# A change to a kernel

A Trainium2 kernel in Tile. Each change is traced through the code before it is run; then its result is given, and at the end why.

## The inputs

From the reference program:

~~~python
D_MODEL = 1024
BATCH = 1
SEQ = 1024
DEPTH = 2
SB_HEADS = 8
SB_HEAD_DIM = 64
SB_WIDTH = SB_HEADS * SB_HEAD_DIM
RET_HEADS = 4
RET_HEAD_DIM = 128
RET_WIDTH = RET_HEADS * RET_HEAD_DIM
EVEN_IN = 3 * SB_WIDTH + 4 * RET_WIDTH
GLA_HEADS = 4
GLA_DK = 128
GLA_DV = 256
GLA_K_WIDTH = GLA_HEADS * GLA_DK
GLA_V_WIDTH = GLA_HEADS * GLA_DV
GLA_GATE_RANK = 16
GLA_GATE_TAU = 16.0
ODD_IN = 2 * GLA_K_WIDTH + 2 * GLA_V_WIDTH + GLA_GATE_RANK
D_FF = 2816
CONV_WIDTH = 3
Q_BLOCK = 128
RET_CHUNK = 128
GLA_CHUNK = 64
ROPE_BASE = 10000.0
EPS = 1e-6
N_EVEN = (DEPTH + 1) // 2
N_ODD = DEPTH // 2
kernel_name = "hybrid_stickbreak_retention_gla_convffn"
_drawn_inputs = setup_inputs
def setup_inputs(seed: int = 0) -> dict:
    key = jax.random.key(seed)
    ks = jax.random.split(key, 20)
    f32 = jnp.float32
    def nrm(k, shape, scale):
        return jax.random.normal(k, shape, f32) * scale
    return {
        'x': nrm(ks[0], (BATCH, SEQ, D_MODEL), 1.0),
        'mix_norm_g': 1.0 + nrm(ks[1], (DEPTH, D_MODEL), 0.02),
        'even_w_in': nrm(ks[2], (N_EVEN, D_MODEL, EVEN_IN), D_MODEL ** -0.5),
        'sb_q_gain': 1.0 + nrm(ks[3], (N_EVEN, SB_HEAD_DIM), 0.02),
        'sb_k_gain': 1.0 + nrm(ks[4], (N_EVEN, SB_HEAD_DIM), 0.02),
        'ret_out_gain': 1.0 + nrm(ks[5], (N_EVEN, RET_HEAD_DIM), 0.02),
        'even_w_out': nrm(ks[6], (N_EVEN, SB_WIDTH + RET_WIDTH, D_MODEL), (SB_WIDTH + RET_WIDTH) ** -0.5),
        'odd_w_in': nrm(ks[7], (N_ODD, D_MODEL, ODD_IN), D_MODEL ** -0.5),
        'gla_w_alpha': nrm(ks[8], (N_ODD, GLA_GATE_RANK, GLA_K_WIDTH), GLA_GATE_RANK ** -0.5),
        'gla_b_alpha': nrm(ks[9], (N_ODD, GLA_K_WIDTH), 0.1),
        'gla_out_gain': 1.0 + nrm(ks[10], (N_ODD, GLA_DV), 0.02),
        'odd_w_out': nrm(ks[11], (N_ODD, GLA_V_WIDTH, D_MODEL), GLA_V_WIDTH ** -0.5),
        'ffn_norm_g': 1.0 + nrm(ks[12], (DEPTH, D_MODEL), 0.02),
        'ffn_w_up': nrm(ks[13], (DEPTH, D_MODEL, 2 * D_FF), D_MODEL ** -0.5),
        'ffn_conv_w': nrm(ks[14], (DEPTH, CONV_WIDTH, D_FF), CONV_WIDTH ** -0.5),
        'ffn_conv_b': nrm(ks[15], (DEPTH, D_FF), 0.01),
        'ffn_w_down': nrm(ks[16], (DEPTH, D_FF, D_MODEL), D_FF ** -0.5),
    }
def setup_inputs(seed=0):
    import zlib
    import numpy as np
    out = dict(_drawn_inputs(seed))
    spreads = {}
    factors = {'sb_q_gain': 8.0,
     'sb_k_gain': 8.0,
     'ret_out_gain': 4.598,
     'gla_b_alpha': 2.909,
     'gla_out_gain': 6.198,
     'ffn_norm_g': 2.784,
     'ffn_conv_b': 7.837}
    for name, (base, spread) in spreads.items():
        noise = np.random.default_rng([zlib.crc32(name.encode()), seed]).standard_normal(out[name].shape)
        drawn = base * np.exp(spread * noise) if base else spread * noise
        out[name] = __import__('jax').numpy.asarray(drawn.astype(out[name].dtype))
    for name, factor in factors.items():
        out[name] = (out[name] * factor).astype(out[name].dtype)
    return out
~~~

## The kernel

This version passes the check below. Parts that the changes do not touch are left out, as marked.

~~~python
import contextlib
import functools
import itertools
import numpy as np
import concourse.bass as bass
import concourse.tile as tile
from concourse import mybir
F32 = mybir.dt.float32
F32R = mybir.dt.float32r
BF16 = mybir.dt.bfloat16
AF = mybir.ActivationFunctionType
ALU = mybir.AluOpType
PSUM = bass.MemoryType.PSUM
P = 128
T = 1024
D = 1024
NC = 8
NF = 22
EPS = 1e-6
HALVES = (slice(0, 512), slice(512, 1024))
# ... lines 21 to 33 left out
class Trunk:
# ... lines 35 to 39 left out
    def pj(self, name, tag="pj"):
# ... lines 41 to 50 left out
    def load_weight(self, src, cols=D):
        parts = []
        for o in range(0, cols, 512):
            n = min(512, cols - o)
            raw = self.wp.tile([P, 512], F32, tag="wr", name="wr", bufs=6)[:, :n]
            self.nc.sync.dma_start(raw, src[:, o:o + n])
            parts.append(raw)
        return parts
    def operand(self, x, engine=None):
        nc = self.nc
        n = x.shape[1]
        hi = self.wp.tile([P, 512], F32R, tag="wh", name="wh", bufs=6)[:, :n]
        self.last_hi = nc.scalar.copy(hi, x).ins
        lo = self.wp.tile([P, 512], F32R, tag="wl", name="wl", bufs=6)[:, :n]
        self.last_lo = (engine or nc.gpsimd).tensor_tensor(lo, x, hi.bitcast(F32), op=ALU.subtract).ins
        return hi, lo
    def split_weight(self, src, cols=D):
        return [self.operand(raw) for raw in self.load_weight(src, cols)]
    def unit(self, ps, ops, half, c, m=P, last=NC - 1):
# ... lines 70 to 72 left out
        hi, lo = ops[c // per]
# ... lines 74 to 77 left out
    def begin(self, gen):
        if gen is not None:
            wait = next(gen, None)
            if wait is not None:
                self.pending.append([wait, gen])
# ... lines 83 to 92 left out
    def split_parts(self, srcs, ops):
        for raw in [r for src in srcs for r in self.load_weight(src)]:
            ops.append(self.operand(raw, self.split_engine))
            yield
    def work(self, units, then=None):
        for (srcs, body), after in zip(units, [u[0] for u in units[1:]] + [then]):
# ... lines 99 to 107 left out
            for i, _ in enumerate(body(ops)):
# ... lines 109 to 118 left out
    def project(self, src, evac, tag="pj"):
        def body(ops):
            for half in range(2):
                ps = self.pj("pj", tag)
                for c in range(NC):
                    self.unit(ps, ops, half, c)
                    if c == NC - 1:
                        self.begin(evac(half, ps))
                    yield
        return [src], body
    def unit_tok(self, o, ws, tb, c, start):
        nc = self.nc
        hi, lo = ws[c // 2]
        w = slice((c % 2) * 256, (c % 2 + 1) * 256)
        t = slice(tb * P, (tb + 1) * P)
# ... lines 134 to 136 left out
    def project_tok(self, srcs, evac, tags=()):
        def body(ws):
            for tp in range(4):
                ps = self.pj("pv", tags[tp] if tp < len(tags) else "pj")
                for k in range(2):
                    for c in range(NC):
                        self.unit_tok(ps[:, k * 256:(k + 1) * 256], ws, 2 * tp + k, c, c == 0)
                        if k == 1 and c == NC - 1:
                            self.begin(evac(tp, ps))
                        if c % 2:
                            yield
        return srcs, body
    def project_tok_chunks(self, ws, evac):
        pss = [self.psum.tile([P, 512], F32, tag=t, name="pv", bufs=2) for t in ("pj", "pj", "z", "z")]
        for c in range(NC):
            for tb in range(NC):
                self.unit_tok(pss[tb // 2][:, tb % 2 * 256:(tb % 2 + 1) * 256], ws, tb, c, c == 0 and tb % 2 == 0)
        for tp, ps in enumerate(pss):
            self.begin(evac(tp, ps))
    def mean(self, name, x, hi, lo):
        nc = self.nc
        nc.scalar.copy(hi, x)
        nc.vector.tensor_tensor(lo, x, hi.bitcast(F32), op=ALU.subtract)
        ps = self.stat(name)
        nc.tensor.matmul(ps, self.ones_r, hi, start=True, stop=False)
        nc.tensor.matmul(ps, self.ones_r, lo, start=False, stop=True)
        return ps
    def rsqrt(self, out, mean, tmp, k=1.0):
        nc = self.nc
        nc.scalar.activation(out, mean, AF.Ln, scale=k, bias=self.eps)
        self.last_exp = nc.scalar.activation(out, out, AF.Exp, scale=-0.5).ins
        nc.vector.scalar_tensor_tensor(tmp, mean, EPS / k, out, op0=ALU.add, op1=ALU.mult)
        nc.vector.scalar_tensor_tensor(tmp, tmp, -0.5 * k, out, op0=ALU.mult, op1=ALU.mult)
        nc.vector.scalar_tensor_tensor(out, tmp, 1.5, out, op0=ALU.add, op1=ALU.mult)
    def norm_begin(self, pool, bufs=1, tags=("ssum0", "ssum1", "nsq")):
        self.np_, self.nbufs, self.ntag, self.ntmp = pool, bufs, tags[2], None
        self.ssum = [pool.tile([P, 512], F32, tag=t, name="ssum", bufs=bufs if tags[0] == tags[1] else 1)
                     for t in tags[:2]]
        self.first_sq = [True, True]
    def square_sum(self, h, on_pool=False, add_on_pool=False, halves=(0, 1)):
        nc = self.nc
        add = (nc.gpsimd if add_on_pool else nc.vector).tensor_tensor
        for i in halves:
            s, ssum = HALVES[i], self.ssum[i]
            if self.first_sq[i]:
                nc.scalar.activation(ssum, h[:, s], AF.Square)
                self.first_sq[i] = False
                continue
            if self.ntmp is None:
                sq = self.np_.tile([P, 512], F32, tag=self.ntag, name="nsq", bufs=self.nbufs)
# ... lines 187 to 193 left out
            add(ssum, ssum, sq, op=ALU.add)
    def norm_chunk(self, c, h, gi):
# ... lines 196 to 199 left out
        hi, lo = [self.xs.tile([P, T], F32R, tag="xs", name=n, bufs=16) for n in ("xhi", "xlo")]
        for s in HALVES if c == 0 else (slice(0, T),):
            nc.scalar.activation(hi[:, s], h[:, s], AF.Copy, scale=g)
            nc.vector.scalar_tensor_tensor(lo[:, s], h[:, s], g, hi[:, s].bitcast(F32), op0=ALU.mult, op1=ALU.subtract)
        self.xhi.append(hi)
        self.xlo.append(lo)
    def norm_half(self, c, h, gi, half):
# ... lines 207 to 211 left out
        nc.scalar.activation(self.xhi[c][:, s], h[:, s], AF.Copy, scale=g)
        nc.vector.scalar_tensor_tensor(self.xlo[c][:, s], h[:, s], g, self.xhi[c][:, s].bitcast(F32),
                                       op0=ALU.mult, op1=ALU.subtract)
        self.square_sum(h, add_on_pool=True, halves=(half,))
    def norm_end(self, tok):
        nc = self.nc
        self.rstd = self.cp.tile([P, T], F32, tag="rstd", name="rstd", bufs=1)
        for s, ssum, tag in zip(HALVES, self.ssum, ("st", "O")):
            ps = self.stat("pn", tag)
            nc.tensor.matmul(ps, self.ones_d, ssum, start=True, stop=True)
            tmp = self.np_.tile([P, 512], F32, tag=self.ntag, name="ntmp", bufs=self.nbufs)
            self.rsqrt(self.rstd[:, s], ps, tmp)
        if tok:
            ps = self.stat("pt")
            for tb in range(NC):
                nc.tensor.matmul(ps[:, tb:tb + 1], self.ssum[tb // 4][:, tb % 4 * P:(tb % 4 + 1) * P],
                                 self.ones_d[:, 0:1], start=True, stop=True)
            self.rstd_tok = self.cp.tile([P, NC], F32, tag="rstdt", name="rstdt", bufs=1)
            tmp = self.np_.tile([P, NC], F32, tag="ntmpt", name="ntmpt", bufs=1)
            self.rsqrt(self.rstd_tok, ps[:, :NC], tmp)
    def out_left(self, wsrc, d, get, engine, early):
        nc = self.nc
        raw = {}
        def load(k):
            unit, o = {"11": (d, 0), "12": (d, 512), "21": (d + 4, 0), "22": (d + 4, 512)}[k]
            raw[k] = get(k) if k in ("21", "22") else self.wp.tile([P, 512], F32, tag="wr", name="wr", bufs=6)
            nc.sync.dma_start(raw[k], wsrc[unit][:, o:o + 512])
        def operand(k):
            return self.operand(raw[k], engine)
        def add(o, a, b, op=ALU.subtract):
            nc.gpsimd.tensor_tensor(raw[o], raw[a], raw[b], op=op)
        def sums():
            load("21")
            load("22")
            raw["s2"] = get("s2")
# ... lines 247 to 268 left out
    def out_lefts(self, wsrc, ds, n, engine=None, early=False):
        def get(i):
            def f(k):
                if i == 0 and k != "s2" and engine is None and not early:
                    return self.wp.tile([P, 512], F32, tag="wr", name="wr", bufs=6)
                return self.lg.tile([P, 512], F32, tag="glo" if k == "22" or (i == 0 and k == "21") else "ghi",
                                    name="wr", bufs=3)
            return f
        ops = [self.out_left(wsrc, d, get(i), engine, early) for i, d in enumerate(ds)]
# ... lines 278 to 282 left out
    def out_sum(self, cat, k, c, engine):
# ... lines 284 to 290 left out
        engine.tensor_tensor(o, a, b, op=ALU.subtract)
    def out_hi(self, cat, k, c):
# ... lines 293 to 296 left out
        return self.nc.scalar.copy(self.right[c][k][0], b).ins
    def out_lo(self, cat, k, c, engine):
        i, j = c, c + 4
        b = cat[i if k in (1, 5, 7) else j][:, HALVES[k in (3, 5, 6)]]
        hi, lo = self.right[c][k]
        return engine.tensor_tensor(lo, b, hi.bitcast(F32), op=ALU.subtract).ins
# ... lines 303 to 312 left out
    def out_first(self, cat, res, norm, mm, gate):
# ... lines 314 to 317 left out
        self.slot = {(c, k): o + c for k, o in ((7, 0), (5, 4), (4, 8), (1, 12), (2, 16), (3, 20), (6, 24))
                     for c in range(4)}
# ... lines 320 to 326 left out
        group = self.out_group((0, 1), self.lefts, self.h, res, True)
        H = functools.partial(self.out_hi, cat)
        L = functools.partial(self.out_lo, cat)
        with tc.manual_schedule(engines=self.MANUAL):
            for c in range(4):
                sm(5, c, g)
            next(norm)
            next(norm)
# ... lines 335 to 338 left out
            next(norm)
            for c in range(4):
                L(1, c, g if c == 3 else v)
            for _ in norm:
# ... lines 343 to 346 left out
            next(group)
# ... lines 348 to 365 left out
        return group
    def out_group(self, ds, ops, h, res, part, cs=range(4)):
# ... lines 368 to 370 left out
        begin = {}
# ... lines 372 to 386 left out
        def sums(block, bank, end):
            for p, d in enumerate(ds):
                d, s = d + (4 if block[0] == "2" else 0), HALVES[block[1] == "2"]
                if (block, p) not in begin:
                    begin[block, p] = h[d][:, s] if not part else \
                        self.rr.tile([P, 512], F32, tag="rr", name="rr", bufs=8)
                    nc.sync.dma_start(begin[block, p], res[d][:, s])
                x = begin[block, p]
# ... lines 395 to 417 left out
    def sb_qk(self, pool, begin=None):
# ... lines 419 to 422 left out
        def split(st, s, ts, key):
# ... lines 424 to 427 left out
            for hd in range(2):
# ... lines 429 to 431 left out
                nc.vector.scalar_tensor_tensor(low, st[own], gain[own], t.bitcast(F32), op0=ALU.mult, op1=ALU.subtract)
# ... lines 433 to 435 left out
        def evac(tp, ps):
            if begin and tp > 1:
                e = [begin() for _ in range(2)]
            else:
                e = [pool.tile([P, 512], F32, tag=t, name=t, bufs=2) for t in ("e0", "e1")]
            es[tp] = e[0]
            rt = self.rstd_tok[:, 2 * tp:2 * tp + 2]
            for j in range(2):
                js = slice(j * 256, (j + 1) * 256)
                nc.scalar.activation(e[1][:, js], ps[:, js], AF.Square, scale=rt[:, j:j + 1])
            r = pool.tile([P, 8], F32, tag="r8", name="r8", bufs=4)
            nc.vector.tensor_reduce(r, e[1].rearrange("p (a b) -> p a b", b=64), axis=mybir.AxisListType.X, op=ALU.add)
            rt = rt.unsqueeze(2).broadcast_to([P, 2, 4])
            if begin:
                nc.vector.tensor_scalar(r, r, 1.0 / 64, None, op0=ALU.mult)
                m, r = r, pool.tile([P, 8], F32, tag="r9", name="r9", bufs=4)
                self.rsqrt(r, m, m)
                nc.vector.tensor_tensor(r.rearrange("p (a b) -> p a b", b=4), r.rearrange("p (a b) -> p a b", b=4), rt, op=ALU.mult)
                yield 1
            else:
                nc.vector.tensor_scalar(r, r, 1.0 / 64, EPS, op0=ALU.mult, op1=ALU.add)
                nc.gpsimd.tensor_tensor(r, r, self.mhalf.broadcast_to([P, 8]), op=ALU.pow)
                r3 = r.rearrange("p (a b) -> p a b", b=4)
                nc.gpsimd.tensor_tensor(r3, r3, rt, op=ALU.mult)
                yield W1
            nc.vector.tensor_tensor(e[0].rearrange("p (a b) -> p a b", b=64), ps.rearrange("p (a b) -> p a b", b=64),
                                    r.unsqueeze(2).broadcast_to([P, 8, 64]), op=ALU.mult)
            if tp % 2 == 0:
                return
            s = HALVES[tp // 2]
            yield W2
            for i, ts in enumerate((q, k)):
                st = self.stat("st")
                for j in range(4):
                    o = j % 2 * 256 + i * P
                    nc.tensor.transpose(st[:, j * P:(j + 1) * P], es[tp - 1 + j // 2][:, o:o + P], self.ident)
                split(st, s, ts, i)
                yield W3
        return q, k, evac
    def sb_attend(self, q, k, v, vc, cat, pool):
# ... lines 476 to 502 left out
        def back(w, qb, hd, b, e, end):
            n = e - b
            tp = self.psum.tile([P, 512], F32, tag="T", name="T", bufs=2)
            for j in range(n // P):
                js = slice(j * P, (j + 1) * P)
                nc.tensor.transpose(tp[:, js], w[:, js], self.ident)
            wt = pool.tile([P, 512], F32, tag="wt", name="wt", bufs=2)
            (nc.vector.tensor_copy if hd else nc.scalar.copy)(wt[:, :n], tp[:, :n])
# ... lines 511 to 536 left out
    def ret_rope(self, src, pool):
        nc = self.nc
        rot = self.lp.tile([P, T], F32, tag="L", name="rot", bufs=10)
        def evac(half, ps):
            s = HALVES[half]
            t = pool.tile([P, 512], F32, tag="e0", name="e0", bufs=2)
            u = pool.tile([P, 512], F32, tag="e1", name="e1", bufs=2)
            nc.vector.tensor_tensor(t, ps, self.cos[:, s], op=ALU.mult)
            nc.vector.tensor_tensor(u[0:64], ps[64:128], self.sin[64:128, s], op=ALU.mult)
            nc.vector.tensor_tensor(u[64:128], ps[0:64], self.sin[0:64, s], op=ALU.mult)
            nc.gpsimd.tensor_tensor(rot[:, s], t, u, op=ALU.add)
        return rot, self.project(src, evac)
    def ret_attend(self, h, q, k, v, vc, cat, pool, com):
# ... lines 550 to 554 left out
        for s in HALVES:
            tp = self.psum.tile([P, 512], F32, tag="T", name="kzT", bufs=2)
            for j in range(4):
                o = s.start + j * P
                nc.tensor.transpose(tp[:, j * P:(j + 1) * P], k[:, o:o + P], self.ident)
            nc.scalar.activation(kz[:, s], tp, AF.Copy, scale=zeta)
            yield 1
        state = None
        for half, s in enumerate(HALVES):
            sc = self.psum.tile([P, 512], F32, tag="T", name="sc", bufs=2)
# ... lines 565 to 599 left out
            def norm(s=s, sq=sq, o=o, last=(h == 3 and half == 1)):
                hi = com.tile([P, 512], F32R, tag="e0", name="e4h", bufs=2) if last else \
                    pool.tile([P, 512], F32R, tag="e4", name="e4h", bufs=1)
                lo = pool.tile([P, 512], F32R, tag="e2", name="e6", bufs=1)
                nc.scalar.copy(hi, sq)
                nc.vector.tensor_tensor(lo, sq, hi.bitcast(F32), op=ALU.subtract)
                yield 2
                ps = self.stat("rs")
                nc.tensor.matmul(ps, self.ones_r, hi, start=True, stop=False)
                nc.tensor.matmul(ps, self.ones_r, lo, start=False, stop=True)
                yield 1
                e = pool.tile([P, 512], F32, tag="e4", name="e4", bufs=1)
                ex = self.epsxi[:, h * P:(h + 1) * P].unsqueeze(1).broadcast_to([P, 4, P])
                nc.vector.scalar_tensor_tensor(sq.rearrange("p (a b) -> p a b", b=P),
                                               ps.rearrange("p (a b) -> p a b", b=P), 8.0, ex,
                                               op0=ALU.mult, op1=ALU.add)
                nc.scalar.activation(e, sq, AF.Ln)
                nc.scalar.activation(e, e, AF.Exp, scale=-0.5)
                yield 2
                nc.vector.tensor_tensor(sq, sq, e, op=ALU.mult)
                nc.vector.scalar_tensor_tensor(sq, sq, -0.5, e, op0=ALU.mult, op1=ALU.mult)
                nc.vector.tensor_tensor(o, o, e, op=ALU.mult)
                if h == 3:
                    nc.vector.scalar_tensor_tensor(cat[:, s], sq, 1.5, o, op0=ALU.add, op1=ALU.mult)
                else:
                    nc.vector.scalar_tensor_tensor(o, sq, 1.5, o, op0=ALU.add, op1=ALU.mult)
                    nc.gpsimd.tensor_tensor(cat[:, s], cat[:, s], o, op=ALU.mult)
            if h == 3 and half == 1:
                self.last_norm = norm()
            else:
                self.begin(norm())
    def gate_products(self):
        ps = [self.pj("pj") for _ in range(2)]
# ... lines 633 to 642 left out
    def gate(self, cat, res, pool, ps, mm):
        nc, norm = self.nc, self.last_norm
        self.lefts = self.out_lefts(self.a["wo_e"], (0, 1), 2)
        u = [None, None]
        def evac(half, step):
            s = HALVES[half]
            if step == 0:
                t = pool.tile([P, 512], F32, tag="e0", name="e0", bufs=2)
                nc.vector.tensor_tensor(t, ps[half], self.rstd[:, s], op=ALU.mult)
                u[half] = t
                i = nc.scalar.activation(t, t, AF.Silu)
                if half == 1:
                    with self.tc.issue_after(i.ins):
                        nc.scalar.preload_act_table_set("natural_log_exp_and_others")
                return i.ins
            else:
                return nc.vector.tensor_tensor(cat[7][:, s], cat[7][:, s], u[half], op=ALU.mult).ins
        return self.out_first(cat, res, norm, mm, evac)
    def mixer_constants(self, pool, even=True):
# ... lines 662 to 664 left out
        self.zeros = pool.tile([P, 1], F32, name="zeros")
        self.ident_bf = pool.tile([P, P], BF16, name="ident_bf")
        self.mneg = pool.tile([P, P], BF16, name="mneg")
        neg = self.wp.tile([P, 512], F32, tag="wr", name="neg", bufs=6)[:, :P]
        nc.sync.dma_start(neg, a["con"][:, 2 * P:])
        nc.vector.tensor_copy(self.ident_bf, self.ident)
        nc.vector.tensor_copy(self.mneg, neg)
        nc.vector.memset(self.zeros, 0.0)
        self.zeros = self.zeros.broadcast_to([P, 512])
    def even_mixer(self, wpre, res):
        nc, tc, a = self.nc, self.tc, self.a
        self.pending, self.ahead, self.split_engine = [], None, None
        cat = [self.ap.tile([P, T], F32, tag="ac", name="cat", bufs=8) for _ in range(NC)]
        def values(com, u, tags=()):
            v = com.tile([P, NC, 256], F32, tag="v", name="v", bufs=2)
            def evac(tp, ps):
                for tb in (2 * tp, 2 * tp + 1):
                    nc.scalar.activation(v[:, tb, :], ps[:, tb % 2 * 256:(tb % 2 + 1) * 256], AF.Copy,
                                         scale=self.rstd_tok[:, tb:tb + 1])
            return v, self.project_tok([a["we_v"][u, 0], a["we_v"][u, 1]], evac, tags)
        with tc.tile_pool(name="lp", bufs=1, reuse_waits="tile") as self.lp, \
                tc.tile_pool(name="com", bufs=1, reuse_waits="tile") as com:
            self.mixer_constants(com)
            with tc.tile_pool(name="sb", bufs=1, reuse_waits="tile") as pool:
                def qk(p):
                    free = iter(("w", "wt", "w", "wt"))
                    def begin():
                        t = next(free)
                        return pool.tile([P, 512], F32, tag=t, name=t, bufs=3 if t == "w" else 2)
                    q, k, evac = self.sb_qk(com, begin if p == 0 else None)
                    if p == 0:
                        self.project_tok_chunks(wpre, evac)
                        return q, k
                    return q, k, self.project_tok([a["we_v"][4 + p, 0], a["we_v"][4 + p, 1]], evac)
                def raw_gate(h):
                    def evac(half, ps):
                        c = cat[4 + h][:, HALVES[half]]
                        nc.vector.tensor_tensor(c, ps, self.rstd[:, HALVES[half]], op=ALU.mult)
                        t = com.tile([P, 512], F32, tag="e1", name="sg", bufs=2)
                        self.gate_sig = nc.scalar.activation(t, c, AF.Sigmoid).ins
                        nc.gpsimd.tensor_tensor(c, c, t, op=ALU.mult)
                    return self.project(a["we_t"][8 + h], evac)
# ... lines 707 to 719 left out
                ROT(nc).tensor_tensor(self.cos, self.cos, self.rstd, op=ALU.mult)
                ROT(nc).tensor_tensor(self.sin, self.sin, self.rstd, op=ALU.mult)
# ... lines 722 to 742 left out
            with tc.tile_pool(name="ret", bufs=1, reuse_waits="tile") as pool:
# ... lines 744 to 767 left out
                group = self.gate(cat, res, com, ps, mm)
        return cat, group
# ... lines 770 to 779 left out
    def direct(self, c, k, x, g):
        nc = self.nc
        hi, lo = self.right[c][k] = self.op(self.slot[c, k])
        nc.scalar.activation(hi, x, AF.Copy, scale=g)
        nc.vector.scalar_tensor_tensor(lo, x, g, hi.bitcast(F32), op0=ALU.mult, op1=ALU.subtract)
    def gla_split(self, k, c, x, engine):
        nc = self.nc
        hi, lo = self.right[c][k] = self.op(self.slot[c, k])
        i = nc.scalar.copy(hi, x)
        engine.tensor_tensor(lo, x, hi.bitcast(F32), op=ALU.subtract)
        return i.ins
    def gla_mixed(self, cs, h, keep=()):
# ... lines 792 to 794 left out
        for i, c in enumerate(cs):
            ga, gb = [self.gains[:, 2 * NC + d:2 * NC + d + 1] for d in (c, c + 4)]
            x, y, z = h[c][:, t1], keep[i] if keep else h[c][:, t2], h[c + 4][:, t2]
            t[c] = x, y, z
            nc.vector.tensor_scalar(x, x, ga, None, op0=ALU.mult)
            nc.vector.scalar_tensor_tensor(y, h[c][:, t2], ga, x, op0=ALU.mult, op1=ALU.subtract)
            nc.vector.scalar_tensor_tensor(z, z, gb, y, op0=ALU.mult, op1=ALU.subtract)
            t2_hi = self.t2_hi = self.gla_split(6, c, z, nc.vector)
        yield
        for c in cs:
            x, y, z = t[c]
            nc.vector.tensor_tensor(x, z, x, op=ALU.subtract)
# ... lines 807 to 810 left out
        for c in cs:
            z, w = t[c][2], h[c + 4][:, t1]
            gb = self.gains[:, 2 * NC + c + 4:2 * NC + c + 5]
            nc.vector.scalar_tensor_tensor(w, w, gb, z, op0=ALU.mult, op1=ALU.subtract)
            self.gla_split(4, c, w, nc.vector)
    def pair_raw(self, u, v):
        raw = {}
        for k, src, s in (("11", u, 0), ("21", v, 0), ("22", v, 1), ("12", u, 1)):
            raw[k] = self.load_weight(src[:, s * 512:(s + 1) * 512], 512)[0]
        return raw
    def project_pair(self, u, v, fin, pool, s2, ahead=False):
# ... lines 822 to 830 left out
                banks[bank] = self.psum.tile([P, 512], F32, tag="T" if bank == "z" else "pj", name="pp", bufs=2)
# ... lines 832 to 843 left out
        nc.scalar.copy(p, product("x", 1))
# ... lines 845 to 847 left out
        nc.scalar.copy(p2, product("x", 6))
        yield
        nc.scalar.copy(p7, product("z", 7))
# ... lines 851 to 857 left out
    def value_operands(self, hp, s):
# ... lines 859 to 861 left out
        raw = {}
        for k, src in (("11", u[0]), ("21", v[0]), ("22", v[1]), ("12", u[1])):
            raw[k] = self.load_weight(src[:, cs], 512)[0]
        return self.up_operands(raw, self.wp.tile([P, 512], F32, tag="wr", name="ws", bufs=6))
    def gla_values(self, s, ops, vt):
# ... lines 867 to 884 left out
        def out(bank, t, cols, first=False):
            for i in range(4):
# ... lines 887 to 889 left out
                if first and s == 0:
                    nc.scalar.copy(o, ps)
# ... lines 892 to 913 left out
    def gla_decay(self, h, ga, pool, fac):
# ... lines 915 to 917 left out
        for s in HALVES:
            ps = self.stat("al", ("st", "O")[s.start > 0])
            nc.tensor.matmul(ps, self.walpha[:, h * P:(h + 1) * P], ga[:, s], start=True, stop=True)
# ... lines 921 to 925 left out
            nc.vector.tensor_tensor(sp, l, sp, op=ALU.subtract)
            nc.vector.tensor_tensor_scan(sp, self.reset, sp, 0.0, op0=ALU.mult, op1=ALU.add)
        sp3 = ek.rearrange("p (a b) -> p a b", b=P)
        nc.vector.tensor_tensor(fac[:, :7], sp3[:, :7, 127], sp3[:, :7, 63], op=ALU.subtract)
# ... lines 930 to 933 left out
        nc.vector.tensor_tensor(sp3, sp3, mid.unsqueeze(2).broadcast_to([P, NC, P]), op=ALU.subtract)
        nc.scalar.activation(eq, ek, AF.Exp, scale=-1.0 / 16)
        nc.scalar.activation(ek, ek, AF.Exp, scale=1.0 / 16)
        nc.vector.tensor_tensor(eq, eq, self.rstd, op=ALU.mult)
        nc.gpsimd.tensor_tensor(ek, ek, self.rstd2, op=ALU.mult)
# ... lines 939 to 949 left out
    def gla_gates(self, h, o, pool, s2, later=None):
        nc = self.nc
        def fin(block, x):
# ... lines 953 to 955 left out
            nc.vector.tensor_tensor(t, x, self.rstd[:, s], op=ALU.mult)
# ... lines 957 to 966 left out
    def gla_attend(self, h, q, k, v, fac, pool):
# ... lines 968 to 970 left out
        cat = [self.ap.tile([P, T], F32, tag="ac", name="go", bufs=8) for _ in range(2)]
        for s in HALVES:
            tp = self.psum.tile([P, 512], F32, tag="z", name="gkT", bufs=2)
            for j in range(4):
                o = s.start + j * P
                nc.tensor.transpose(tp[:, j * P:(j + 1) * P], k[:, o:o + P], self.ident)
            nc.scalar.copy(kt[:, s], tp)
        state = None
        for half, s in enumerate(HALVES):
            sc = self.psum.tile([P, 512], F32, tag="T", name="gsc", bufs=2)
# ... lines 981 to 1024 left out
    def odd_mixer(self, start, dec, outs, res):
        nc, tc, a = self.nc, self.tc, self.a
        def pool(name, side="left"):
            return tc.alloc_tile_pool(name=name, bufs=1, side=side, reuse_waits="tile")
        h, first, mixed, keep = start
        def decay_input():
            raw = self.load_weight(a["wod_a"], P)[0].rearrange("p (c m) -> p c m", m=16)
            w = self.wp.tile([P, 512], F32R, tag="wh", name="wa", bufs=6)[:, :256]
            w3 = w.rearrange("p (c m) -> p c m", m=32)
# ... lines 1034 to 1040 stand in the diff
                    c += 4 * (k in (2, 3))
                    nc.tensor.matmul(o[:32], w[:, c * 32:c * 32 + 32], hi, start=(first and c % 4 == 0), stop=False,
                                     skip_group_check=True)
                    nc.tensor.matmul(o[:16], w[:, c * 32:c * 32 + 16], lo, start=False, stop=(last and c % 4 == 3),
                                     skip_group_check=True)
            add(ps[0], 1, True, True)
            nc.scalar.copy(t, ps[0][:32])
            add(ps[1], 2, True, True)
            add(ps[0], 5, False, False)
# ... lines 1050 to 1056 stand in the diff
        for _ in self.gla_values(0, first, v[0]):
            pass
        t2_hi = self.t2_hi
        for i, (x, half) in enumerate(self.late):
            with self.tc.issue_after(t2_hi) if i > 1 else contextlib.nullcontext():
                self.square_sum(x, add_on_pool=False, halves=(half,))
        self.norm_end(False)
        keep.release()
        self.np_.release()
        ops = self.value_operands(0, 1)
        ops = itertools.chain([next(ops) for _ in range(1)], ops)
        p1 = pool("gla1")
        fac = [p1.tile([P, NC], F32, name=f"fac{h}") for h in range(4)]
        self.mixer_constants(p1, False)
        for _ in self.gla_mixed((2, 3), h):
            pass
# ... lines 1073 to 1081 stand in the diff
        self.rstd2 = dp.tile([P, T], F32, name="rstd2")
        nc.vector.tensor_tensor(self.rstd2, self.rstd, self.rstd, op=ALU.mult)
        decay_input()
        work = self.gla_values(1, ops, v[0])
        e = [None] * 4
        def decay(h):
            e[h] = self.gla_decay(h, ga, dp, fac[h])
            if h > 0:
                for i, t in enumerate(e[h]):
                    nc.sync.dma_start(dec[2 * h - 2 + i], t)
# ... lines 1092 to 1102 stand in the diff
        decay(3)
        dp.release()
        p2 = pool("gla2")
        later = []
        for h in range(4):
            if h > 0:
                e[h] = [self.ap.tile([P, T], F32, tag="ac", name="e", bufs=8) for _ in range(2)]
                for i, t in enumerate(e[h]):
# ... lines 1111 to 1128 left out
        cat = []
# ... lines 1130 to 1135 left out
        old, self.slot = self.right, dict(zip([(c, k) for k in (1, 2, 3, 6, 7, 5, 4) for c in range(4)], free))
# ... lines 1137 to 1139 left out
        hi, lo = functools.partial(self.out_hi, cat), functools.partial(self.out_lo, cat)
# ... lines 1141 to 1154 left out
        group = self.out_group((0, 1), [itertools.chain(iter(m), o) for m, o in zip(self.made, self.lefts)],
                               self.h, res, True, (0, 1, 3, 2))
        with tc.manual_schedule(engines=self.MANUAL):
# ... lines 1158 to 1195 left out
            next(group)
# ... lines 1197 to 1203 left out
            next(group)
# ... lines 1205 to 1224 left out
            next(group)
# ... lines 1226 to 1232 left out
            next(group)
# ... lines 1234 to 1237 left out
            for _ in group:
# ... lines 1239 to 1241 left out
    def ffn_direct(self, c, k, h, gi):
# ... lines 1243 to 1245 left out
        hi, lo = self.right[c][k] = self.op(self.slot[c, k])
        nc.scalar.activation(hi, h[d][:, s], AF.Copy, scale=g)
        nc.vector.scalar_tensor_tensor(lo, h[d][:, s], g, hi.bitcast(F32), op0=ALU.mult, op1=ALU.subtract)
    def ffn_mixed(self, cs, h, gi, tmp):
# ... lines 1250 to 1253 left out
        def split(c, k, x, engine):
            hi, lo = self.right[c][k] = self.op(self.slot[c, k])
            i = nc.scalar.copy(hi, x)
            j = engine.tensor_tensor(lo, x, hi.bitcast(F32), op=ALU.subtract)
            return i.ins, j.ins
        for c in cs:
            ga, gb = [self.gains[:, gi * NC + d:gi * NC + d + 1] for d in (c, c + 4)]
            x, y, z = t[c] = tmp(c)
            v.tensor_scalar(x, h[c][:, t1], ga, None, op0=ALU.mult)
            v.scalar_tensor_tensor(y, h[c][:, t2], ga, x, op0=ALU.mult, op1=ALU.subtract)
            v.scalar_tensor_tensor(z, h[c + 4][:, t2], gb, y, op0=ALU.mult, op1=ALU.subtract)
            split(c, 6, z, v)
        for c in cs:
            x, y, z = t[c]
            v.tensor_tensor(x, z, x, op=ALU.subtract)
# ... lines 1269 to 1271 left out
        for c in cs:
            z = t[c][2]
            gb = self.gains[:, gi * NC + c + 4:gi * NC + c + 5]
            v.scalar_tensor_tensor(z, h[c + 4][:, t1], gb, z, op0=ALU.mult, op1=ALU.subtract)
            last = split(c, 4, z, v)
        return last
    def up_weights(self, layer, j):
        a = self.a
        raw = {}
        for k, unit, s in (("11", j, 0), ("21", NF + j, 0), ("22", NF + j, 1), ("12", j, 1)):
            raw[k] = self.load_weight(a["wup"][layer, unit][:, s * 512:(s + 1) * 512], 512)[0]
        return raw
    def up_operands(self, raw, s2):
        g = self.nc.gpsimd.tensor_tensor
        a11, a12, a21, a22 = [raw[k] for k in ("11", "12", "21", "22")]
        yield self.operand(a11)
        yield self.operand(a12)
        g(a21, a11, a21, op=ALU.subtract)
        g(s2, a22, a21, op=ALU.subtract)
# ... lines 1291 to 1295 left out
        g(a12, a12, s2, op=ALU.subtract)
        yield self.operand(a12)
    def ffn_up(self, layer, j, pools, gout, stores, first=None, mid=None, stats=None):
# ... lines 1299 to 1331 left out
        nc.scalar.copy(p, x)
# ... lines 1333 to 1337 left out
        nc.scalar.copy(p2, product("x", 6))
        nc.scalar.copy(p7, product("z", 7))
# ... lines 1340 to 1345 left out
        ev(u[:, 2:514], u[:, 2:514], self.rstd[:, t1], ALU.mult)
        ev(u[:, 514:], product("x", 3), self.rstd[:, t2], ALU.mult)
# ... lines 1348 to 1351 left out
        ev(uc, uc, self.rstd, ALU.mult)
# ... lines 1353 to 1358 left out
    def load_a(self, g, k, m):
# ... lines 1360 to 1363 left out
        if k in ("11", "12"):
            t = self.wp.tile([P, 512], F32, tag="wr", name="wr", bufs=6)
# ... lines 1366 to 1369 left out
    def load_b(self, g, k, m):
# ... lines 1371 to 1374 left out
        if k in ("11", "21"):
            t = self.lg.tile([P, 512], F32, tag={"11": "ghi", "21": "glo"}[k], name="gb", bufs=3)
# ... lines 1377 to 1380 left out
    def mix_a(self, g, k, m):
        tt = self.nc.gpsimd.tensor_tensor
        a11, a21, a22 = [self.da[g, m, i] for i in ("11", "21", "22")]
        if k == 1:
            tt(a21, a11, a21, op=ALU.subtract)
        else:
            s2 = self.da[g, m, "s2"] = self.da.get((g, m, "s2")) or self.stage_a(g, m, "s2")
            tt(s2, a22, a21, op=ALU.subtract)
    def mix_b(self, g, m):
# ... lines 1390 to 1393 left out
        tt(b12, b22, b12, op=ALU.subtract)
        tt(t2, b12, b11, op=ALU.add)
    def prep_a(self, g, k, m):
# ... lines 1397 to 1402 left out
        elif k == 3:
            tt(a12, a12, s2, op=ALU.subtract)
# ... lines 1405 to 1409 left out
    def prep_b(self, g, k, m):
# ... lines 1411 to 1415 left out
        if k == 5:
            tt(b11, b22, t2, op=ALU.subtract)
        elif k == 4:
            tt(b21, b21, t2, op=ALU.subtract)
        x = {1: b11, 2: b21, 6: t2, 7: b12, 5: b11, 4: b21, 3: b22}[k]
        hi, lo = self.op(self.dslot[m, k])
        nc.scalar.copy(hi, x)
        tt(lo, x, hi.bitcast(F32), op=ALU.subtract)
# ... lines 1424 to 1428 left out
    def ffn_down(self, h, after, before_last):
# ... lines 1430 to 1455 left out
        for i, (g, k) in enumerate(steps):
# ... lines 1457 to 1475 left out
    def layer(self, cat, group, wout, res, gi, layer, after, final, gsp):
# ... lines 1477 to 1484 left out
        if not final:
# ... lines 1486 to 1492 left out
            with contextlib.ExitStack() as st:
                for i in self.after:
                    st.enter_context(tc.issue_after(i))
                for k in (None, 7, 5, 4):
                    if k is not None:
                        self.out_right(cat, k, range(4))
                    next(group, None)
        begin = self.last_sum
        for _ in self.out_group((2, 3), self.out_lefts(wout, (2, 3), 0, nc.vector), h, res, False):
# ... lines 1502 to 1504 left out
        self.slot = dict(zip([(c, k) for c in range(2) for k in (1, 2, 3, 6, 7, 5, 4)] +
                             [(c, k) for k in (1, 3, 2, 6, 7, 5, 4) for c in (2, 3)], free))
# ... lines 1507 to 1511 left out
        self.norm_begin(self.lg, 3, ("glo", "glo", "glo"))
        t = wk[1].tile([P, T], F32, tag="uc", name="nsq", bufs=1)
        self.ntmp = [t[:, s] for s in HALVES] + [self.lg.tile([P, 512], F32, tag="glo", name="nsq", bufs=3)]
        def tmp(c):
            if c < 3:
                return [self.lg.tile([P, 512], F32, tag="ghi", name="bt", bufs=3) for _ in range(3)]
            u, v = [wk[1].tile([P, T], F32, tag="g", name="bt", bufs=2) for _ in range(2)]
            return u[:, :512], u[:, 512:], v[:, :512]
        for c in range(2):
            with tc.issue_after(begin):
# ... lines 1522 to 1535 left out
        first = [ops, mid, lambda: self.norm_end(False)]
# ... lines 1537 to 1585 left out
        def before_last():
            if not final:
# ... lines 1588 to 1593 left out
                self.norm_begin(self.lg, 3, ("ghi", "ghi", "glo"))
# ... lines 1595 to 1608 left out
        mixed = self.gla_mixed((0, 1), h, [self.lg.tile([P, 512], F32, tag="ghi", name="y", bufs=3),
# ... lines 1610 to 1612 left out
    def run(self):
        nc, tc, a = self.nc, self.tc, self.a
        with tc.tile_pool(name="cp", bufs=1) as self.cp, \
                tc.tile_pool(name="ap", bufs=1) as self.ap, \
                tc.tile_pool(name="wp", bufs=1) as self.wp, \
                tc.tile_pool(name="dp", bufs=1, space=bass.MemoryType.DRAM) as dp:
            self.psum = tc.alloc_tile_pool(name="psm", bufs=1, space=PSUM)
# ... lines 1620 to 1626 left out
            ps = self.psum.tile([P, 512], F32, tag="T", name="warm", bufs=2)
            for _ in range(WARM):
                nc.tensor.matmul(ps[:, :P], warm, warm, start=True, stop=True)
            wpre = []
            h = []
            for c in range(NC):
                t = self.ap.tile([P, T], F32, tag="ac", name="x", bufs=8)
                if c == 0:
                    wraw = self.load_weight(a["we_v"][4, 0][:, :512], 512)
                    wpre.append(self.operand(wraw[0], nc.vector))
# ... lines 1637 to 1642 left out
                if c == 1:
                    wpre.append(self.operand(wraw[0]))
                if c == 3:
                    wpre += self.split_weight(a["we_v"][4, 1])
            self.ones_r = cp.tile([P, P], F32R, name="ones_d")
            self.ones_d = self.ones_r.bitcast(F32)
            ones = self.wp.tile([P, 512], F32, tag="wr", name="ones", bufs=6)[:, :P]
            nc.vector.memset(ones, 1.0 / 1024)
            nc.vector.tensor_copy(self.ones_r, ones)
# ... lines 1652 to 1661 left out
            nc.vector.tensor_scalar(self.cols[:, 0:1], self.cols[:, 0:1], 0.125, None, op0=ALU.mult)
            spill = [dp.tile([P, T], F32, name=f"spill{c}") for c in range(NC)]
            with tc.tile_pool(name="nrm0", bufs=1, reuse_waits="tile") as np_:
                self.norm_begin(np_, 4)
                for c in range(NC + LAG):
                    if c < NC:
                        self.norm_chunk(c, h[c], 0)
                    if c >= LAG:
                        d = c - LAG
                        self.square_sum(h[d], on_pool=d in SQP, add_on_pool=d in ADP)
                self.norm_end(True)
            res = [a["xT"][c] for c in range(NC)]
            cat, group = self.even_mixer(wpre, res)
            gsp = [dp.tile([P, T], F32, name=f"g{j}") for j in range(NF)]
            def after0(d, s, h):
                nc.sync.dma_start(spill[d][:, s], h[d][:, s])
                self.gla_block(d, HALVES.index(s), h[d])
            def after1(d, s, h):
                nc.sync.dma_start(self.out[d * P:(d + 1) * P, s], h[d][:, s])
            start = self.layer(cat, group, a["wo_e"], res, 1, 0, after0, False, gsp)
            dec = [dp.tile([P, T], F32, name=f"dec{i}") for i in range(6)]
            outs = [dp.tile([P, T], F32, name=f"outs{i}") for i in range(6)]
# ... lines 1684 to 1686 left out
def _units(w, m):
    k, n = w.shape
    return np.ascontiguousarray(
        w.reshape(NC, P, n // m, m).transpose(2, 1, 0, 3).reshape(n // m, P, NC * m))
def _units_tok(w):
    k, n = w.shape
    return np.ascontiguousarray(
        w.reshape(2, 4, P, n // 256, 256).transpose(3, 0, 2, 1, 4).reshape(n // 256, 2, P, 1024))
def _constants():
    con = np.zeros((P, 3 * P), np.float32)
    j = np.arange(P)[:, None]
    i = np.arange(P)[None, :]
    con[:, :P] = j == i
    con[:, P:2 * P] = i >= j
    con[:, 2 * P:] = np.where(i >= j, -2.0 ** 100, 0.0)
    inv = np.float32(10000.0) ** (-np.arange(64, dtype=np.float32) / np.float32(64))
    ang = (np.arange(T, dtype=np.float32)[None, :] * inv.astype(np.float32)[:, None]).astype(np.float32)
    cos, sin = np.cos(ang.astype(np.float64)), np.sin(ang.astype(np.float64))
    rope = np.stack([np.concatenate([cos, cos]), np.concatenate([sin, -sin])]).astype(np.float32)
    lg = np.log1p(-np.exp2(-5.0 - np.arange(4)))
    pos = np.arange(P)
    zeta = np.exp(lg[:, None] * (127 - pos)) * 128.0 ** -0.5
    dcol = np.exp(-lg[:, None] * (pos + 1)) * 128.0 ** -0.5
    epsxi = EPS * np.exp(-2 * lg[:, None] * (pos + 1))
    epsxi = np.broadcast_to(epsxi.reshape(1, 512), (P, 512))
    return (con, rope, zeta.T.astype(np.float32), dcol.T.astype(np.float32),
            np.ascontiguousarray(epsxi.astype(np.float32)))
def _layout(i):
    f = {k: np.asarray(v) for k, v in i.items()}
# ... lines 1716 to 1718 left out
    cols = np.zeros((P, 24), np.float32)
# ... lines 1720 to 1726 left out
    gains = np.stack([f["mix_norm_g"][0], f["ffn_norm_g"][0], f["mix_norm_g"][1], f["ffn_norm_g"][1]])
    conv = np.concatenate([f["ffn_conv_w"], f["ffn_conv_b"][:, None, :]], axis=1)
    return {
        "xT": np.ascontiguousarray(f["x"][0].T).reshape(NC, P, T),
        "gains": np.ascontiguousarray(gains.reshape(4, NC, P).transpose(2, 0, 1).reshape(P, 32)),
        "cols": cols,
# ... lines 1733 to 1739 stand in the diff
        "wo_e": _units(f["even_w_out"][0], P),
        "wod_t": _units(np.concatenate([wo[:, 0:1024], wo[:, 2048:3072]], axis=1), P),
        "wod_v": _units_tok(wo[:, 1024:2048]),
        "wod_a": _units(wo[:, 3072:3088], 16)[0],
        "wo_o": _units(f["odd_w_out"][0], P),
        "wup": np.stack([_units(f["ffn_w_up"][l], P) for l in range(2)]),
        "wdn": f["ffn_w_down"].reshape(2, NF, P, D),
    }
def kernel(**inputs):
# ... lines 1749 to 1758 left out
    return np.ascontiguousarray(r.results[0]["out_0_dram"].T)[None]
~~~

## The check

Each version is built for the chip and then run in the instruction-level simulator with its race detector on. The run must end, and the outputs must be finite and agree with the reference within bounds. A version can fail by a data race, a semaphore race, a deadlock, NaN or inf, wrong values, a read of memory that it has not written, or a refusal by the build. The simulator fills memory that was never written with NaN and refuses most reads of bytes that still belong to an earlier tile. Tile gives a tile its slot at its first write; tiles of one tag take their slots in the order in which the code first writes them, while other ready work may be reordered; a deadlock over slots is found when the kernel is built.

## Change 1, to the kernel above

~~~diff
--- before.py
+++ after.py
@@ -1034,7 +1034,7 @@
             nc.scalar.copy(w3[:, :, :16], raw)
             nc.gpsimd.tensor_tensor(w3[:, :, 16:], raw, w3[:, :, :16].bitcast(F32), op=ALU.subtract)
             ps = [self.pj("pa") for _ in range(2)]
-            t = self.wp.tile([P, 512], F32, tag="wr", name="t", bufs=6)[:32]
+            t = dp.tile([32, 512], F32, tag="gr", name="t", bufs=1)
             def add(o, k, first, last):
                 for c in range(4):
                     hi, lo = self.right[c][k]
@@ -1050,7 +1050,11 @@
             add(ps[0], 3, False, True)
             nc.vector.tensor_tensor(t, ps[1][:32], t, op=ALU.add)
             for x, s in zip((t, ps[0][:32]), HALVES):
-                nc.vector.tensor_tensor(ga[:, s], x, self.rstd[:32, s], op=ALU.mult)
+                raw = dp.tile([32, 512], F32, tag="gr", name="gr", bufs=1)
+                nc.vector.tensor_tensor(raw, x, self.rstd[:32, s], op=ALU.mult)
+                nc.scalar.copy(ga[:32, s], raw)
+                nc.scalar.copy(ga[64:, s], raw)
+                nc.vector.tensor_tensor(ga[32:64, s], raw, ga[:32, s].bitcast(F32), op=ALU.subtract)
         v = [self.vp.tile([P, NC, 512], F32, tag="v", name="gv", bufs=1)]
         for _ in mixed:
             pass
@@ -1073,9 +1077,12 @@
         def s2():
             return p1.tile([P, 512], F32, tag="s2", name="s2", bufs=1)
         dp = pool("dec")
-        ga = dp.tile([32, T], F32, tag="ga", name="ga")
-        self.walpha = dp.tile([32, 512], F32, name="walpha")
-        nc.sync.dma_start(self.walpha, a["walpha"])
+        ga = dp.tile([96, T], F32R, tag="ga", name="ga")
+        self.walpha = dp.tile([96, 512], F32R, name="walpha")
+        raw = dp.tile([96, 512], F32, tag="gr", name="walpha", bufs=1)
+        nc.sync.dma_start(raw, a["walpha"])
+        nc.scalar.copy(self.walpha, raw)
+        nc.gpsimd.tensor_tensor(self.walpha[64:], raw[64:], self.walpha[64:].bitcast(F32), op=ALU.subtract)
         self.reset = dp.tile([P, 512], BF16, name="reset")
         nc.vector.memset(self.reset, 1.0)
         nc.vector.memset(self.reset.rearrange("p (a b) -> p a b", b=P)[:, :, 0:1], 0.0)
@@ -1092,11 +1099,11 @@
         def step(n):
             for _ in itertools.islice(work, n):
                 pass
-        step(2)
+        step(1)
         decay(0)
-        step(2)
+        step(3)
         decay(1)
-        step(2)
+        step(3)
         decay(2)
         step(7)
         self.gla_qk(0, *e[0], p1, s2())
@@ -1733,7 +1740,7 @@
         "con": con,
         "rope": rope,
         "epsxi": epsxi,
-        "walpha": np.concatenate([f["gla_w_alpha"][0]] * 2),
+        "walpha": np.concatenate([f["gla_w_alpha"][0]] * 6),
         "conv": np.ascontiguousarray(conv.reshape(2, 4, NF, P).transpose(0, 3, 2, 1).reshape(2, P, NF * 4)),
         "we_t": _units(np.concatenate([we[:, 1536:2560], we[:, 3072:3584]], axis=1), P),
         "we_v": _units_tok(np.concatenate([we[:, 1024:1536], we[:, 2560:3072], we[:, :1024].reshape(D, 2, 4, P).transpose(0, 2, 1, 3).reshape(D, 1024)], axis=1)),
~~~

### Trace

1. Hunks in order.
 - Hunk 1: in `decay_input`, `t` moves from `self.wp` tag `wr` (bufs=6) to `dp` tag `gr`, shape `[32, 512]`, bufs=1.
 - Hunk 2: the write into `ga` becomes a product into a new `raw` (`dp`, tag `gr`, bufs=1), two scalar copies into `ga[:32, s]` and `ga[64:, s]`, and a vector subtract into `ga[32:64, s]`.
 - Hunk 3: `ga` grows to `[96, T]` F32R. `self.walpha` becomes `[96, 512]` F32R, built from a `raw` staging tile (`gr`, bufs=1) by DMA, scalar copy and a gpsimd subtract on rows 64 to 95.
 - Hunk 4: the `step` counts change from 2, 2, 2 to 1, 3, 3.
 - Hunk 5: the host `walpha` is repeated 6 times instead of 2.

2. Hunk 5 and the shape of `walpha`. `GLA_GATE_RANK` is 16, so 6 copies give 96 rows of 512. The DMA target `raw` is `[96, 512]`. The shapes match.

3. Numerics of the K=96 product. `ps` rows 0 to 15 come from the high weight part plus the low input term, and rows 16 to 31 from the low weight part, since `w3[:, :, :16]` is high and `w3[:, :, 16:]` is low. Their sum is the gate input, and both row groups meet the same 16 rows of `walpha`. In the new form rows 0 to 31 hold high(x), rows 32 to 63 hold x minus high(x), and rows 64 to 95 hold high(x) again. `walpha` rows 0 to 63 are high(w) and rows 64 to 95 are w minus high(w). The matmul gives high·high + low·high + high·low. That is the intended three-term split, with only low·low dropped.

4. Does the in-place subtract lose its high part? `nc.gpsimd.tensor_tensor(self.walpha[64:], raw[64:], self.walpha[64:].bitcast(F32), op=ALU.subtract)` reads and writes the same elements at the same addresses. Each of the 32 rows first receives high(w) from the scalar copy, which Tile orders before it. All operands are in SBUF, so GpSimd may take them.

5. Operand legality in hunk 2. `nc.scalar.copy(ga[64:, s], raw)` reads partitions 0 to 31 and writes 64 to 95. It is a single-input 32-partition move between quadrant starts, a shift like that in `ret_rope`'s `u[0:64]` from `ps[64:128]`. The vector subtract into `ga[32:64, s]` has two SBUF inputs, `raw` and `ga[:32, s]`, both starting in quadrant 0. The hang described in the Trainium skill's "VectorE: DVE Perf Modes" needs two SBUF inputs in different quadrants, so it does not arise here.

6. The matmul in `gla_decay` takes `self.walpha[:, h * P:(h + 1) * P]` as 96 by 128 and `ga[:, s]` as 96 by 512, both F32R, from partition 0. The output is `[128, 512]` fp32, 2048 bytes, one bank. Every `ga` row group is written for both halves, since the loop visits `HALVES` 0 and 1 and each trip writes 0:32, 32:64 and 64:96. No unwritten row reaches the matmul.

7. Tag `gr`, walked slot by slot. Every tile of the tag has bufs=1, so the tag owns one slot, of 512 × 4 = 2048 bytes per partition. In order of first write the tiles are:
 - A: the `walpha` staging tile, first written by `nc.sync.dma_start(raw, a["walpha"])`.
 - B: `t`, first written by `nc.scalar.copy(t, ps[0][:32])`.
 - C0: `raw` of trip 0.
 - C1: `raw` of trip 1.

8. A to B. A's last reader is the gpsimd subtract of hunk 3, traced before `decay_input()` is called. It depends only on the DMA and the scalar copy. A can therefore be released before B's first write. This handover is sound.

9. B to C0: can B be released before C0 takes the slot? B's accesses are the copy out of `ps[0]`, then `nc.vector.tensor_tensor(t, ps[1][:32], t, op=ALU.add)`, then whatever trip 0 does with `x`. The loop is `for x, s in zip((t, ps[0][:32]), HALVES)`, so in trip 0 `x` is `t`. The instruction is `nc.vector.tensor_tensor(raw, x, self.rstd[:32, s], op=ALU.mult)`. It reads B and is also the first write of C0.

10. Following that instruction. A tile receives its slot at its first write, so this multiply must obtain the only `gr` slot for C0. The slot is held by B until all of B's accessors are finished, and the multiply is itself one of them. It therefore waits on a release that depends on the multiply. No reordering helps, because both ends are one instruction. A different `name` does not separate the tiles, since the explicit tag is `gr` in both calls. `dp` is also the same pool: `decay_input` has no printed assignment to `dp`, and the closure reads `dp = pool("dec")`.

11. Could `reuse_waits="tile"` in the pool let C0 overlay B element by element? The name suggests the granularity of the waits on reuse, and nothing printed makes it an alias between two live tiles. The nearest passing pattern with one slot is `norm()` in `ret_attend`: `e4` is reused at bufs=1, but there `hi` is last read by the `ones_r` matmul before `e` is first written by the `AF.Ln` activation. The new instruction has no such gap.

12. Trip 1 for completeness. `x` is `ps[0][:32]`, so C1 needs only C0's release. C0's readers are two scalar copies and one vector subtract, all traced before C1's multiply. That handover would close.

13. The old code had no such cycle: `t` lived in `wr`, and the product went straight into `ga`, which has its own tag. The change created the overlap by moving `t` into the same one-slot tag as the new `raw`.

14. Hunk 4. The steps before `step(7)` total 1+3+3 = 7 against 6 before, so `work` runs one item further ahead. The bodies of `gla_values` and `gla_decay` are mostly left out, so their finer slot order cannot be traced here. The finding above does not depend on it.

15. Weighing. The split arithmetic, the shapes, the engine rules and the `walpha` staging hold. The multiply of trip 0 needs the slot of a tile that it reads itself, on every schedule. `decay_input()` is called unconditionally, so the builder's slot allocation should meet this cycle before any simulation. The forecast is a deadlock over the `gr` slot, found when the kernel is built.

Verdict before the run: it deadlocks (chance of passing: 3 in 100).

### Result

The version deadlocked.

~~~text
DeadlockException: Deadlock detected!
Tile gr_12452 (needed by I-12453, InstTensorTensor from kernel.py::1054) is waiting for a slot of tag 'gr' (without tag= or offset=, a tile's tag is its name) of pool 'dec' (bufs=1); all of that tag's slots are held by t_12417.
Tile pp_12814 (needed by I-12815, InstMatmult from kernel.py::836) is waiting for a slot of tag 'pj' of pool 'psm' (bufs=2); all of that tag's slots are held by pa_12415, pp_12796.
Tile wh_13211 (needed by I-13212, InstTensorCopy from kernel.py::63) is waiting for a slot of tag 'wh' (without tag= or offset=, a tile's tag is its name) of pool 'wp' (bufs=6); all of that tag's slots are held by wh_12810, wh_13108, wh_13126, wh_13152, wh_13169, wh_13188.
Tile wr_13547 (needed by I-13548, InstDMACopy from kernel.py::56) is waiting for a slot of tag 'wr' (without tag= or offset=, a tile's tag is its name) of pool 'wp' (bufs=6); all of that tag's slots are held by wr_13101, wr_13103, wr_13265, wr_13267, wr_13269, wr_13271.
If the tiles on a line above must be live at the same time, raise bufs= for their tag or give some of them another tag.
  line 1763, in kernel: with tile.TileContext(nc) as tc:
~~~

## Trying a fix

Steps 9 and 10 found this: gr_12452 is trip 0's `raw`, first written by I-12453 at line 1054, and t_12417 is the `t` it reads, holding the one `gr` slot of pool 'dec'. Reusing `t` for both products removes the second tile without another slot.

~~~diff
--- before.py
+++ after.py
@@ -1051,9 +1051,8 @@
             nc.vector.tensor_tensor(t, ps[1][:32], t, op=ALU.add)
             for x, s in zip((t, ps[0][:32]), HALVES):
-                raw = dp.tile([32, 512], F32, tag="gr", name="gr", bufs=1)
-                nc.vector.tensor_tensor(raw, x, self.rstd[:32, s], op=ALU.mult)
-                nc.scalar.copy(ga[:32, s], raw)
-                nc.scalar.copy(ga[64:, s], raw)
-                nc.vector.tensor_tensor(ga[32:64, s], raw, ga[:32, s].bitcast(F32), op=ALU.subtract)
+                nc.vector.tensor_tensor(t, x, self.rstd[:32, s], op=ALU.mult)
+                nc.scalar.copy(ga[:32, s], t)
+                nc.scalar.copy(ga[64:, s], t)
+                nc.vector.tensor_tensor(ga[32:64, s], t, ga[:32, s].bitcast(F32), op=ALU.subtract)
         v = [self.vp.tile([P, NC, 512], F32, tag="v", name="gv", bufs=1)]
         for _ in mixed:
~~~

Trip 0 multiplies `t` in place; trip 1 overwrites it from `ps[0]` after trip 0's two copies and subtract, an order Tile keeps. Only the sound handover from the `walpha` staging tile remains in `gr`. The `pj`, `wh` and `wr` waits look like consequences. Left over are the 2048 bytes that `gr` adds to pool `dec` beside left-out allocations, and the new step counts, which could hide a second slot fault. A pass is likely. Chance of passing: 85 in 100.

The patched version passed the check.

The run confirms that with `t` carrying both products the build finds no slot cycle, so the `pj`, `wh` and `wr` waits went with the first; the bytes of `gr` and the step counts passed too. No hunk was tested alone, and the patched version was not run on a chip. The patch cures the fault and keeps the whole split. Trip 1 waits for trip 0's readers, as the one-slot `raw` already required.

## Why change 1 failed

The deciding rule, that a tile gets its slot at its first write and waits for a free one of its tag, comes from the stated check and the message. An instruction that reads the holder of a tag's only slot therefore cannot be the first write of the next tile. Before the change `t` lay in `wr` and the product went straight into `ga`, so no instruction both read and first wrote tiles of one tag here.

On a chip. The build stops while the instructions are being ordered, so no program exists and nothing reaches a chip.

The trace in hindsight. Steps 9 and 10 decided it, and the message confirms the waiting instruction, the tag and the holder. Step 14 is right about the totals 7 and 6, but "so `work` runs one item further ahead" holds only at `decay(2)`: before `decay(0)` the new code has taken 1 item against 2, and before `decay(1)` 4 against 4. As the step itself says, the finer slot order there lies in left-out bodies of `gla_values` and `gla_decay`; the patched version keeps these counts and passed. Step 11 guessed at `reuse_waits="tile"` from its name; the result settles that it did not let `raw` share the slot of a live `t`. The three-term split of step 3 was first run in the patched version, with `t` in place of `raw`, and its outputs were within the bounds.

To carry over. When a change puts two tiles under one tag with bufs=1, look for an instruction that reads the older tile and is the first write of the newer one, running the first loop trip with its real operands. With more slots the same fault arises when all of the tag's slots are held and none of them can be released before the instruction has run. A different `name` does not separate them when `tag` is the same.
